# A change to a kernel

A Trainium2 kernel in raw Bass. Each change is traced through the code before it is run; then its result is given, and at the end why.

## The inputs

From the reference program:

~~~python
D_MODEL = 1024
BATCH = 1
SEQ = 256
DEPTH = 2
N_HEADS = 16
N_KV_HEADS = 4
HEAD_DIM = D_MODEL // N_HEADS
KV_GROUP = N_HEADS // N_KV_HEADS
QKV_DIM = (N_HEADS + 2 * N_KV_HEADS) * HEAD_DIM
SCALE = HEAD_DIM ** -0.5
GRID_W = 64
ROPE_THETA = 10000.0
ROPE_AXIS_DIM = HEAD_DIM // 2
Q_BLOCK = 128
WINDOW = 128
N_MIXERS = 2
N_REL_BUCKETS = 32
REL_MAX_DIST = 128
N_GROUPS = 4
EXPERTS_PER_GROUP = 4
N_EXPERTS = N_GROUPS * EXPERTS_PER_GROUP
TOP_K_IN_GROUP = 2
D_EXPERT = D_MODEL // 2
NORM_EPS = 1e-6
NEG_INF = -1e30
kernel_name = 'hybrid_axial_window_gqa_hier_moe_encoder'
_drawn_inputs = setup_inputs
def setup_inputs(seed: int = 0) -> dict:
    key = jax.random.key(seed)
    ks = jax.random.split(key, 16)
    f32 = jnp.float32
    nrm = lambda k, shape, scale: jax.random.normal(k, shape, f32) * scale
    return {
        'x': nrm(ks[0], (BATCH, SEQ, D_MODEL), 1.0),
        'ln_mix': 1.0 + nrm(ks[1], (DEPTH, D_MODEL), 0.02),
        'w_qkv': nrm(ks[2], (DEPTH, D_MODEL, QKV_DIM), D_MODEL ** -0.5),
        'q_norm': 1.0 + nrm(ks[3], (DEPTH, HEAD_DIM), 0.02),
        'k_norm': 1.0 + nrm(ks[4], (DEPTH, HEAD_DIM), 0.02),
        'w_o': nrm(ks[5], (DEPTH, N_HEADS * HEAD_DIM, D_MODEL), (N_HEADS * HEAD_DIM) ** -0.5),
        'rel_bias': nrm(ks[6], (N_HEADS, N_REL_BUCKETS), 0.5),
        'sinks': nrm(ks[7], (DEPTH // N_MIXERS, N_HEADS), 0.5),
        'ln_ffn': 1.0 + nrm(ks[8], (DEPTH, D_MODEL), 0.02),
        'w_group': nrm(ks[9], (DEPTH, D_MODEL, N_GROUPS), D_MODEL ** -0.5),
        'w_expert': nrm(ks[10], (DEPTH, D_MODEL, N_EXPERTS), D_MODEL ** -0.5),
        'w1': nrm(ks[11], (DEPTH, N_EXPERTS, D_MODEL, D_EXPERT), D_MODEL ** -0.5),
        'w3': nrm(ks[12], (DEPTH, N_EXPERTS, D_MODEL, D_EXPERT), D_MODEL ** -0.5),
        'w2': nrm(ks[13], (DEPTH, N_EXPERTS, D_EXPERT, D_MODEL), D_EXPERT ** -0.5),
    }
def setup_inputs(seed=0):
    import zlib
    import numpy as np
    out = dict(_drawn_inputs(seed))
    spreads = {}
    factors = {'ln_mix': 8.0, 'q_norm': 3.485, 'k_norm': 8.0, 'sinks': 8.0}
    for name, (base, spread) in spreads.items():
        noise = np.random.default_rng([zlib.crc32(name.encode()), seed]).standard_normal(out[name].shape)
        drawn = base * np.exp(spread * noise) if base else spread * noise
        out[name] = __import__('jax').numpy.asarray(drawn.astype(out[name].dtype))
    for name, factor in factors.items():
        out[name] = (out[name] * factor).astype(out[name].dtype)
    return out
~~~

## The kernel

This version passes the check below. Parts that the changes do not touch are left out, as marked.

~~~python
from contextlib import ExitStack
import concourse.bass as bass
import numpy as np
from concourse import mybir
F32 = mybir.dt.float32
I32 = mybir.dt.int32
ALU = mybir.AluOpType
ACT = mybir.ActivationFunctionType
AX = mybir.AxisListType.X
P = 128
D = 1024
SEQ = 256
TT = SEQ // P
KB = D // P
DEPTH = 2
# ... lines 16 to 22 left out
GROUPS, PER_GROUP = 4, 4
EXPERTS = GROUPS * PER_GROUP
DE = 512
FB = DE // P
PAIRS = EXPERTS // 2
# ... lines 28 to 31 left out
LOGITS = GROUPS + EXPERTS
REL = 2 * SEQ
STEPS = 2 * TT
SLICES = 2 * STEPS
DUOS = 2 * SLICES
def shape_constants():
    i = np.arange(P)
    ident = np.eye(P, dtype=np.float32)
    before = (i[:, None] < i[None, :]).astype(np.float32)
    slot = np.broadcast_to(np.arange(SLOTS, dtype=np.float32), (P, SLOTS))
    place_no = slot + np.float32(1.0)
    group = np.broadcast_to(np.arange(EXPERTS, dtype=np.float32) // PER_GROUP, (P, EXPERTS))
    half = HD // 4
# ... lines 45 to 49 left out
    table = np.concatenate([ident, ident[:, ::-1], before, slot, place_no, group, rope], 1).astype(np.float32)
# ... lines 51 to 61 left out
def encoder(nc, x, ln_mix, w_qkv, q_norm, k_norm, w_o, rel_bias, sinks, ln_ffn, w_group, w_expert,
            w1, w3, w2, table, spread, out):
    with ExitStack() as ctx:
        def sb(name, shape, dt=F32):
            return ctx.enter_context(nc.sbuf_tensor(name, shape, dt))
        def sem(name):
            return ctx.enter_context(nc.semaphore(name))
        x_sb = sb("x_sb", [P, TT, D])
# ... lines 70 to 74 left out
        ones = sb("ones", [P, P])
        ropet = sb("ropet", [P, 2, 2, TT, HD])
        wr = sb("wr", [P, KB, LOGITS])
        gqk = sb("gqk", [P, DEPTH, 2, HD])
        gains = sb("gains", [P, 2 * DEPTH, KB])
        next_gains = sb("next_gains", [P, DEPTH, KB])
        sink = sb("sink", [P, HEADS])
        stat = sb("stat", [P, 133])
        posm = sb("posm", [P, TT, EXPERTS])
        comb = sb("comb", [P, TT, EXPERTS])
        flag = sb("flag", [P, DEPTH], I32)
        ps = ctx.enter_context(nc.psum_tensor("ps", [P, 8, 512], F32))
# ... lines 87 to 90 left out
        before, o = consts[:, o:o + P], o + P
        slot_no, o = consts[:, o:o + SLOTS], o + SLOTS
        place_no, o = consts[:, o:o + SLOTS], o + SLOTS
        group_no, o = consts[:, o:o + EXPERTS], o + EXPERTS
# ... lines 95 to 99 left out
        def ring_w13(which, kh):
            return w13_view(ring[:, 2 * which + kh, :])
        def ring_w2(kh):
            return w2_view(ring[:, 4 + kh, :])
        wqkv = [attw[:, u, :].rearrange("p (k f) -> p k f", k=KB) for u in range(3)]
        wo = attw[:, 3:5, :].rearrange("p u f -> p (u f)").rearrange("p (b f) -> p b f", b=KB)
        def odd_w13(which, kh):
            return w13_view(attw[:, 2 * which + kh, :])
        def odd_w2(kh):
            return ring_w2(1) if kh else w2_view(attw[:, 4, :])
# ... lines 110 to 115 left out
        prob = attw[:, 1, 2048:4096].rearrange("p (b h k) -> p b h k", b=4, h=2)
# ... lines 117 to 121 left out
        mix_rows = ring[0:DEPTH * KB, 5, 0:128]
        ffn_rows = ring[0:DEPTH * KB, 5, 128:256]
# ... lines 124 to 126 left out
        SMALL = 2 * DEPTH * HD + HEADS
# ... lines 128 to 138 left out
        rt = [work[:, 3584 + 32 * n:3616 + 32 * n] for n in range(14)]
# ... lines 140 to 149 left out
        rc = stat[:, 119:127].rearrange("p (b h) -> p b h", b=4)
# ... lines 151 to 160 left out
        bias_written, out_written = sem("bias_written"), sem("out_written")
# ... lines 162 to 165 left out
                                                             sem("rstd_ready"))
        xt_done, xt_copied = sem("xt_done"), sem("xt_copied")
        qkv_done, sq_done, hms_ready, hms_log, hroot_ready = (sem("qkv_done"), sem("sq_done"), sem("hms_ready"), sem("hms_log"),
                                                              sem("hroot_ready"))
        qkn_ready, turned, turn_copied = sem("qkn_ready"), sem("turned"), sem("turn_copied")
        scored, max_ready, exp_done, rc_ready = sem("scored"), sem("max_ready"), sem("exp_done"), sem("rc_ready")
        p_ready, p1_ready = sem("p_ready"), sem("p1_ready")
# ... lines 173 to 179 stand in the diff
        dve_step, act_step = sem("dve_step"), sem("act_step")
        half_squared, base_ready, tile_log, tile_root, tile_rstd = (sem("half_squared"), sem("base_ready"), sem("tile_log"),
                                                                    sem("tile_root"), sem("tile_rstd"))
        pg0_built, wo_half_used = sem("pg0_built"), sem("wo_half_used")
        ident_landed, rows_landed, small_spread = sem("ident_landed"), sem("rows_landed"), sem("small_spread")
        next_gains_landed = sem("next_gains_landed")
        class MoeSems:
# ... lines 187 to 206 left out
        main = MoeSems("m_", 0)
        extra = [MoeSems(f"x{L}_", 1) for L in range(DEPTH)]
        extra_landed = [sem(f"extra_landed{L}") for L in range(DEPTH)]
        first_banks = (6, 1, 7, 0)
        next_banks = (0, 6, 7, 6)
        def sum_bank(tt, half):
            return (4, 2)[tt] + half
        w1v = w1.rearrange("l (q e) (p h k) f -> l q h e p k f", e=2, h=2, p=P)
        w3v = w3.rearrange("l (q e) (p h k) f -> l q h e p k f", e=2, h=2, p=P)
        w2v = w2.rearrange("l (q e) (p h k) f -> l q h e p k f", e=2, h=2, p=P)
        def duo_place(u):
            step, b = divmod(u, 4)
# ... lines 219 to 225 stand in the diff
            eng.wait_ge(flag_ready, L + 1)
            return eng.value_load(flag[0:1, L:L + 1], min_val=0, max_val=1)
        block = ctx.enter_context(nc.Block())
        @block.sync
        def _(sp):
            def load_wqkv(L, u):
                c = (NQ, 0, 512)[u]
# ... lines 233 to 236 left out
                else:
                    sp.dma_start(wqkv[u], src).then_inc(wq_landed[u - 1], 16)
            def load_wkv(L, kq):
                src = w_qkv[L].rearrange("(k p) f -> p k f", p=P)[:, 2 * kq:2 * kq + 2, NQ:NQ + 512]
                sp.dma_start(wqkv[0][:, 2 * kq:2 * kq + 2, :], src).then_inc(wkv_landed[kq], 16)
            def load_router(L):
                sp.dma_start(wr[:, :, 0:GROUPS], w_group[L].rearrange("(k p) g -> p k g", p=P)).then_inc(wr_landed, 16)
                sp.dma_start(wr[:, :, GROUPS:LOGITS], w_expert[L].rearrange("(k p) g -> p k g", p=P)).then_inc(wr_landed, 16)
            def load_wo(L, a):
                wov = w_o[L].rearrange("(a c j d) f -> c d a j f", a=2, c=2, j=4)
                for c in range(2):
                    sp.dma_start(wo[HD * c:HD * c + HD, 4 * a:4 * a + 4, :], wov[c, :, a]).then_inc(wo_landed, 16)
            def load_unit(L, pair, u, landed, dst=None):
# ... lines 250 to 252 left out
                for e in range(2):
                    sp.dma_start(dst[:, e], view[L, pair, u % 2, e]).then_inc(landed, 16)
# ... lines 255 to 260 left out
            def load_over(L, i):
                n = PAIRS * L + i
                load_pair = load_odd if i % 2 else load_even
                def load_last():
                    sp.wait_ge(main.w2_used, 3 * n + 3)
                    load_unit(L, i + 1, 5, last_landed)
                for u in range(4):
                    if (i == 2 and u == 2) or (i >= 3 and u == 1):
                        load_last()
                    if i + 2 < PAIRS:
                        sp.wait_ge(main.w13_used, 4 * n + u + 1)
                        load_pair(L, i + 2, (u,))
                if i + 2 < PAIRS:
                    sp.wait_ge(main.w2_used, 3 * n + 1)
# ... lines 275 to 278 left out
            sp.dma_start(x_sb[:, 0, :], xv[:, 0, :]).then_inc(x_landed[0], 16)
            for kq in range(4):
                load_wkv(0, kq)
            sp.dma_start(x_sb[:, 1, :], xv[:, 1, :]).then_inc(x_landed[1], 16)
            sp.dma_start(ffn_rows, ln_ffn.rearrange("l (k p) -> (l k) p", p=P)).then_inc(rows_landed, 16)
            sp.dma_start(rel_rows, rel_bias).then_inc(rows_landed, 16)
            sp.dma_start(spread_sb, spread).then_inc(spread_landed, 16)
# ... lines 286 to 290 left out
            sp.wait_ge(bias_written, 16)
            load_unit(0, 0, 5, last_landed)
            for L in range(DEPTH):
                n = PAIRS * (L + 1)
                sp.wait_ge(qkv_done, 6 * (L + 1))
                load_odd(L, 1, (2,))
                load_router(L)
                if L == 0:
                    sp.dma_start(next_gains[:, :, :], ln_ffn.rearrange("l (p k) -> p l k", p=P)).then_inc(next_gains_landed, 16)
                if L:
                    sp.wait_ge(max_ready, DUOS * (L + 1))
                    load_unit(L, 0, 5, last_landed)
                sp.wait_ge(pv_done, SLICES * (L + 1))
                load_odd(L, 1, (0, 1))
                sp.wait_ge(wo_half_used, L + 1)
                load_odd(L, 1, (3,))
                sp.wait_ge(wo_done, 4 * (L + 1))
# ... lines 308 to 310 left out
                if L + 1 < DEPTH:
                    sp.wait_ge(main.w13_used, 4 * n - 3)
                    load_wqkv(L + 1, 0)
                    sp.wait_ge(main.w13_used, 4 * n - 2)
                    load_wqkv(L + 1, 1)
                    sp.wait_ge(main.w13_used, 4 * n - 1)
                    load_wqkv(L + 1, 2)
                    sp.wait_ge(main.w13_used, 4 * n)
                    sp.wait_ge(main.w2_used, 3 * n - 2)
                    for a in range(2):
                        load_wo(L + 1, a)
                with sp.If(more_rounds(sp, L) > 0):
                    with sp.Fori(0, ROUNDS - 1) as r:
                        with sp.Fori(0, PAIRS) as i:
                            sp.wait_ge(extra[L].w2_used, r * (3 * PAIRS) + 3 * i + 1)
                            for u in range(6):
                                load_unit(L, i, u, extra_landed[L])
                    sp.wait_ge(extra[L].scattered, (ROUNDS - 1) * PAIRS)
                if L + 1 < DEPTH:
# ... lines 330 to 343 stand in the diff
            pool.dma_start(bias_dram, bias_rows).then_inc(bias_written, 16)
            def scale_probs(L, u):
                pool.wait_ge(rc_ready, DUOS * L + u + 1)
                for h in range(1 if shared(u) else 2):
                    last = pool.tensor_scalar(prob[:, u % 4, h, :], prob[:, u % 4, h, :], rc[:, u % 4, h:h + 1], None, ALU.mult)
                last.then_inc(p_ready, 1)
            def load_bias(u):
                b = u % 4
                tt, h = duo_place(u)
                if u >= 4:
                    pool.wait_ge(max_ready, DUOS + u - 3)
# ... lines 355 to 357 left out
            for u in range(DUOS):
                scale_probs(0, u)
            pool.wait_ge(bias_written, 16)
            pool.wait_ge(qkv_done, 6 * (DEPTH - 1) + 1)
            for u in range(4):
                load_bias(u)
            for u in range(DUOS):
                if u + 4 < DUOS:
# ... lines 366 to 368 left out
        def _(act):
            act.dma_start(ident, table[:, 0:P]).then_inc(ident_landed, 16)
            act.dma_start(mix_rows, ln_mix.rearrange("l (k p) -> (l k) p", p=P)).then_inc(turn_landed, 16)
            for n, row in enumerate((q_norm, k_norm)):
                act.dma_start(small_rows[:, P * n:P * n + P].rearrange("p (l d) -> p l d", l=DEPTH),
                              row.unsqueeze(0)).then_inc(small_landed, 16)
            act.dma_start(small_rows[:, 2 * P:SMALL], sinks).then_inc(small_landed, 16)
            act.dma_start(consts[:, P:TABLE], table[:, P:TABLE]).then_inc(table_landed, 16)
            def square_x(L):
                for tt in range(TT):
# ... lines 379 to 386 stand in the diff
                                   accum_out=ssq[:, tt:tt + 1]).then_inc(squared, 1)
                act.wait_ge(ms_ready, L + 1)
                act.activation(log, ms, ACT.Ln).then_inc(ms_log, 1)
                act.wait_ge(ms_log, L + 1)
                act.activation(root, log, ACT.Exp, scale=-0.5).then_inc(root_ready, 1)
            def square_tile(L, tt):
                n = TT * L + tt
                for half in range(2):
                    part = x_sb[:, tt, 512 * half:512 * half + 512]
# ... lines 396 to 407 left out
                    act.copy(ps[:, sum_bank(tt, half), :], part).then_inc(seeded, 1)
            def scale_tile(L, tt):
# ... lines 410 to 413 left out
                bank = sum_bank(tt, 0)
                seeds = ps[:, bank:bank + 2, :].rearrange("p h f -> p (h f)").rearrange("p (q k) -> p k q", k=KB)
                act.activation(x_sb[:, tt, :].rearrange("p (k q) -> p k q", k=KB), seeds, ACT.Copy,
                               scale=rstd[:, tt:tt + 1]).then_inc(x_scaled, 1)
            for L in range(DEPTH):
# ... lines 419 to 432 left out
                def copy_k():
                    act.wait_ge(turned, 5 * L + 1)
                    act.copy(kT.rearrange("p a t -> p (a t)"), ps[:, 6, :]).then_inc(turn_copied, 1)
                def copy_q(n):
                    a, tt = divmod(n, 2)
                    act.wait_ge(turned, 5 * L + 2 + n)
                    act.copy(qT[:, a, tt].rearrange("p j q -> p (j q)"),
                             ps[:, (7, 6, 4, 5)[n], :]).then_inc(turn_copied, 1)
                def exps(u):
                    act.wait_ge(max_ready, DUOS * L + u + 1)
                    if u >= 4:
                        act.wait_ge(pt_done, DUOS * L + u - 3)
                    tt, h0 = duo_place(u)
                    for h in range(2):
                        src, scale = ((ps[:, u % 4, 256 * h:256 * h + 256], q_scale[:, tt, h0 + h:h0 + h + 1]) if L == 0 else
                                      (prob[:, u % 4, h, :], 1.0))
                        last = act.activation(prob[:, u % 4, h, :], src, ACT.Exp, bias=nb[:, u % 2, h:h + 1],
# ... lines 450 to 454 left out
                def copy_probs(u):
                    v, c = divmod(u, 2)
                    act.wait_ge(pt_done, DUOS * L + u + 1)
                    if v >= 2:
                        act.wait_ge(pv_done, SLICES * L + v - 1)
                    act.copy(pT[v % 2][:, c],
                             ps[:, 6, :].rearrange("p (t q) -> p t q", t=TT)).then_inc(pt_copied, 1)
                for g in range(4):
                    square_heads(g)
                    if g == 3:
                        copy_k()
                    inverse_head_rms(g)
                    if L == 0 and g == 1:
                        act.wait_ge(bias_made, 1)
                        act.copy(bias_rows, ps[0:HEADS, 3, 0:REL]).then_inc(bias_copied, 1)
                copy_q(0)
                exps(0)
# ... lines 472 to 479 stand in the diff
                for u in range(4, DUOS):
                    if u == 7:
                        copy_q(2)
                    copy_probs(u - 2)
                    if u == 10:
                        copy_q(3)
                    exps(u)
# ... lines 487 to 490 left out
                copy_probs(DUOS - 2)
                copy_probs(DUOS - 1)
# ... lines 493 to 495 left out
                for n in range(2):
                    act.wait_ge(exp_in, 2 * L + n + 1)
                    if n == 0:
                        act.activation(rt[8][:, 0:TT * GROUPS], rt[8][:, 0:TT * GROUPS], ACT.Exp).then_inc(exp_out, 1)
                    else:
                        act.activation(rt[9][:, 0:TT], rt[9][:, 0:TT], ACT.Exp).then_inc(exp_out, 1)
                def moe_pair(m, R, i, last=False):
# ... lines 503 to 506 left out
                    for kh in range(2):
                        act.wait_ge(m.ht_done, 2 * n + kh + 1)
                        act.copy(hT[:, 2 * kh:2 * kh + 2, :].rearrange("p k s -> p (k s)"),
                                 ps[:, 6 + kh, 0:2 * P]).then_inc(m.ht_copied, 1)
                    act.wait_ge(m.pc_turned, n + 1)
                    act.copy(pcT, ps[:, 1, 0:P]).then_inc(m.pct_copied, 1)
                    for half in range(2):
# ... lines 514 to 517 left out
                        for e in range(2):
                            to, of = SLOTS * (2 + e), SLOTS * (2 * e + 1)
                            ins = act.copy(y_sb[to:to + SLOTS, 512 * half:512 * half + 512], ps[of:of + SLOTS, half, :])
                        if last and half == 0:
                            ins.then_inc(m.y1_half, 1)
                    ins.then_inc(m.y1_copied, 1)
                with act.Fori(0, PAIRS - 1) as i:
                    moe_pair(main, L, i)
                moe_pair(main, L, PAIRS - 1, last=True)
                with act.If(more_rounds(act, L) > 0):
                    with act.Fori(0, ROUNDS - 1) as r:
                        with act.Fori(0, PAIRS - 1) as i:
# ... lines 530 to 535 stand in the diff
                    act.wait_ge(main.scattered, PAIRS * (L + 1))
                    act.copy(x_sb[:, 1, 512:D], ps[:, sum_bank(1, 1), :]).then_inc(moe_out_act, 1)
        @block.vector
        def _(dve):
            steps = [0]
            def step(ins):
                steps[0] += 1
                ins.then_inc(dve_step, 1)
                dve.wait_ge(dve_step, steps[0])
            dve.memset(ones[:, :], 1.0)
            dve.memset(rel_t[BUCKETS:BUCKETS + 1, :], NEG).then_inc(consts_set, 1)
            dve.wait_ge(gains_turned, 1)
            dve.tensor_copy(gains[:, 0:DEPTH, :].rearrange("p n k -> p (n k)"), ps[:, 0, 0:DEPTH * KB]).then_inc(gains_ready, 1)
            dve.wait_ge(gains_ready, 1)
            def copy_small():
                dve.wait_ge(small_spread, 1)
                dve.tensor_copy(gqk.rearrange("p l w d -> p w l d"),
                                ps[:, 2, 0:2 * P].rearrange("p (w l d) -> p w l d", w=2, l=DEPTH))
                step(dve.tensor_copy(sink[:, :], ps[:, 2, 2 * P:SMALL]))
            def copy_rows():
                dve.wait_ge(gains_turned, 2)
                dve.tensor_copy(gains[:, DEPTH:2 * DEPTH, :].rearrange("p n k -> p (n k)"), ps[:, 3, 0:DEPTH * KB])
# ... lines 558 to 571 left out
            def mean_square(L):
                dve.wait_ge(squared, TT * (L + 1))
                dve.tensor_scalar(ms, ssq, 1.0 / D, EPS, ALU.mult, ALU.add).then_inc(ms_ready, 1)
            def inverse_rms(L):
# ... lines 576 to 578 left out
                dve.scalar_tensor_tensor(rstd, near, 1.5, root, ALU.add, ALU.mult).then_inc(rstd_ready, 1)
                dve.wait_ge(rstd_ready, L + 1)
            def start_mean_square(L, tt):
                n = TT * L + tt
                dve.wait_ge(half_squared, 2 * n + 1)
                dve.tensor_scalar(base[:, tt:tt + 1], first_sum[:, tt:tt + 1], 1.0 / D, EPS, ALU.mult, ALU.add).then_inc(base_ready, 1)
            def tile_inverse_rms(L, tt):
# ... lines 586 to 589 left out
                dve.scalar_tensor_tensor(at(ms), at(second_sum), 1.0 / D, at(base), ALU.mult, ALU.add)
# ... lines 591 to 593 left out
                dve.scalar_tensor_tensor(at(rstd), at(near), 1.5, at(root), ALU.add, ALU.mult).then_inc(tile_rstd, 1)
                dve.wait_ge(tile_rstd, n + 1)
            def copy_xt(L, tt):
                for kh in range(2):
                    dve.wait_ge(xt_done, 8 * L + 2 * tt + kh + 1)
                    g = gains[:, L, 4 * kh:4 * kh + 4].unsqueeze(2).broadcast_to([P, 4, P])
                    dve.tensor_tensor(xT[:, 4 * kh:4 * kh + 4, P * tt:P * tt + P],
                                      ps[:, 4 + 2 * tt + kh, :].rearrange("p (k q) -> p k q", k=4), g,
                                      ALU.mult).then_inc(xt_copied, 1)
            def copy_xr(L, tt, kh):
                dve.wait_ge(xt_done, 8 * L + 4 + 2 * tt + kh + 1)
                g = gains[:, L + DEPTH, 4 * kh:4 * kh + 4].unsqueeze(2).broadcast_to([P, 4, P])
                dve.tensor_tensor(xr[tt][:, 4 * kh:4 * kh + 4, :],
                                  ps[:, 6 * tt + kh, :].rearrange("p (k q) -> p k q", k=4), g, ALU.mult).then_inc(xt_copied, 1)
            def head_norm(L, g, only=None):
# ... lines 609 to 621 left out
                def mean_squares():
                    dve.wait_ge(sq_done, 6 * L + g + 1)
                    step(dve.tensor_reduce(hs[:, 0:nh], sq[:, 0:w].rearrange("p (h d) -> p h d", h=nh), AX, ALU.add))
                    dve.tensor_scalar(hm[:, 0:nh], hs[:, 0:nh], ms_r2[:, tt:tt + 1], EPS, ALU.mult, ALU.add).then_inc(hms_ready, 1)
# ... lines 626 to 636 left out
                def add_rotated():
                    if part and slot >= 2:
                        dve.wait_ge(turned, 5 * L + slot)
                    dve.tensor_tensor(dst, shaped(t1), shaped(t2), ALU.add).then_inc(qkn_ready, 1)
                def inverse_norms():
# ... lines 642 to 644 left out
                    step(dve.scalar_tensor_tensor(hn[:, 0:nh], hn[:, 0:nh], 1.5, hr[:, 0:nh], ALU.add, ALU.mult))
# ... lines 646 to 662 left out
                for n, do in enumerate(parts):
# ... lines 664 to 676 left out
            def duo_max(L, u):
                bank = ps[:, u % 4, :].rearrange("p (h k) -> p h k", h=2)
                dve.wait_ge(scored, DUOS * L + u + 1)
                if L == 0:
                    step(dve.tensor_reduce(mx[:, u % 2, :], bank, AX, ALU.max))
# ... lines 682 to 688 left out
                if u >= 4:
                    dve.wait_ge(pt_done, DUOS * L + u - 3)
                for h in range(2):
                    ins = dve.tensor_tensor_reduce(prob[:, b, h, :], bank[:, h, :], bias_sb[b][:, h, :], SCALE,
                                                   sink[:, h0 + h:h0 + h + 1], ALU.add, ALU.max, mx[:, u % 2, h:h + 1])
                step(ins)
                dve.tensor_scalar(nb[:, u % 2, :], mx[:, u % 2, :], -1.0, None, ALU.mult).then_inc(max_ready, 1)
            def invert_sum(L, u):
                dve.wait_ge(exp_done, DUOS * L + u + 1)
                total = sm[:, u % 2, :]
                if L == 1:
                    step(dve.tensor_tensor(rs[:, u % 2, :], total, se[:, u % 2, :], ALU.add))
                    total = rs[:, u % 2, :]
# ... lines 702 to 711 stand in the diff
                if s == 0:
                    dve.wait_ge(qkv_done, 6 * (L + 1))
                dve.tensor_copy(oT[:, 4 * a:4 * a + 4, P * tt:P * tt + P],
# ... lines 715 to 722 stand in the diff
            at_e = top_at[:, 8 * TT:16 * TT].rearrange("p (t w) -> p t w", t=TT)
# ... lines 724 to 737 stand in the diff
                dve.wait_ge(sel_ready, TT * L + tt + 1)
            def place(L, tt):
                dve.wait_ge(pos_done, TT * L + tt + 1)
                step(dve.scalar_tensor_tensor(posm[:, tt, :], ps[:, 0, 64 + E * tt:64 + E * tt + E], 1.0, sel[:, tt, :], ALU.add, ALU.mult))
                places = place_no.unsqueeze(1).broadcast_to([P, PER_GROUP, SLOTS])
# ... lines 743 to 748 stand in the diff
            def weigh_choice_in(L):
                dve.tensor_tensor(eg, lg8[:, :, 0:GROUPS], top_g[:, :, 0:1].broadcast_to([P, TT, GROUPS]), ALU.subtract)
                dve.tensor_tensor(e12.unsqueeze(2), top_e[:, :, 1:2], top_e[:, :, 0:1], ALU.subtract)
                step(dve.tensor_tensor(oh2, sel, oh1, ALU.subtract))
                step(dve.tensor_tensor(eg, eg, rstd.unsqueeze(2).broadcast_to([P, TT, GROUPS]), ALU.mult))
                dve.tensor_tensor(e12, e12, rstd, ALU.mult).then_inc(exp_in, 2)
                dve.wait_ge(exp_in, 2 * L + 2)
            def weigh_choice(L):
                dve.wait_ge(exp_out, 2 * L + 2)
                dve.tensor_scalar(second_w, e12, 1.0, None, ALU.add)
                step(dve.tensor_reduce(sum_g, eg, AX, ALU.add))
# ... lines 760 to 762 left out
                dve.tensor_tensor(oh1, oh1, first_w.unsqueeze(2).broadcast_to([P, TT, E]), ALU.mult)
                step(dve.tensor_tensor(oh2, oh2, second_w.unsqueeze(2).broadcast_to([P, TT, E]), ALU.mult))
                step(dve.tensor_tensor(comb[:, :, :], oh1[:, :, :], oh2[:, :, :], ALU.add))
            def experts(t, n, count):
                return t[:, :, n:n + count] if isinstance(n, int) else t[:, :, bass.ds(n, count)]
            def spread_over(t, n, count):
                return experts(t, n, count).unsqueeze(3).broadcast_to([P, TT, count, SLOTS])
# ... lines 770 to 776 left out
            def copy_gathered(L, m, G, q, bank):
                dve.wait_ge(m.gathered, QUARTERS * G + q + 1)
                g = next_gains[:, L, 2 * q:2 * q + 2].unsqueeze(2).broadcast_to([P, 2, 2 * P])
                dve.tensor_tensor(xg[:, 2 * q:2 * q + 2, :], ps[:, bank, :].rearrange("p (k c) -> p k c", k=2), g,
                                  ALU.mult).then_inc(m.xg_copied, 1)
            def moe_pair(L, m, R, i, group, j, first=False, last=False):
                n = PAIRS * R + i
                G = GROUPS * R + group
                if not first:
                    dve.wait_ge(m.pc_turned, n)
                dve.wait_ge(m.pg_built, (GROUPS + m.credit) * R + group + m.credit + 1)
# ... lines 788 to 794 left out
                for kh in range(2):
                    part = slice(2 * kh, 2 * kh + 2)
                    dve.tensor_tensor(h[:, part], h[:, part], ps[:, 7, :].rearrange("p (q k) -> p k q", k=FB)[:, part],
                                      ALU.mult).then_inc(m.h_ready, 1)
                if j and not last:
                    for q in range(QUARTERS):
                        copy_gathered(L, m, G + 1, q, next_banks[q])
# ... lines 802 to 812 left out
            def first_group(L, m, R):
                dve.wait_ge(next_gains_landed, 16)
                for q, bank in enumerate(first_banks):
                    copy_gathered(L, m, GROUPS * R, q, bank)
            def moe_round(L, m, R, first):
                moe_pair(L, m, R, 0, 0, 0, first=first)
                with dve.Fori(0, GROUPS - 1) as g:
                    moe_pair(L, m, R, 2 * g + 1, g, 1)
                    moe_pair(L, m, R, 2 * g + 2, g + 1, 0)
                moe_pair(L, m, R, PAIRS - 1, GROUPS - 1, 1, last=True)
            for L in range(DEPTH):
# ... lines 824 to 833 left out
                if L == 0:
                    make_rotary_tables()
                    copy_rows()
                else:
                    step(dve.tensor_tensor(gqk[:, L, 1, :], gqk[:, L, 1, :], gqk[:, L, 0, :], ALU.mult))
                for g in range(4):
                    head_norm(L, g)
# ... lines 841 to 854 stand in the diff
                duo_max(L, 10)
                duo_max(L, 11)
                invert_sum(L, 10)
                head_norm(L, 5, 3)
                for u in range(11, DUOS - 1):
                    duo_max(L, u + 1)
                    invert_sum(L, u)
                    if u == 11 or u == 14:
                        copy_o(L, 1 if u == 11 else 2)
                invert_sum(L, DUOS - 1)
                def add_attention(n):
                    tt, half = divmod(n, 2)
                    dve.wait_ge(wo_done, 4 * L + n + 1)
                    xs = x_sb[:, tt, 512 * half:512 * half + 512]
                    dve.tensor_tensor(xs, xs, ps[:, sum_bank(tt, half), :], ALU.add).then_inc(attn_added, 1)
# ... lines 870 to 872 left out
                dve.memset(lg8, NEG)
# ... lines 874 to 877 left out
                choose(L, 0)
                add_attention(2)
                place(L, 0)
                start_mean_square(L, 1)
                copy_xr(L, 1, 0)
                add_attention(3)
                copy_xr(L, 1, 1)
# ... lines 885 to 892 stand in the diff
                with dve.If(more_rounds(dve, L) > 0):
                    m = extra[L]
                    dve.wait_ge(main.scattered, PAIRS * (L + 1))
                    with dve.Fori(0, ROUNDS - 1) as r:
                        dve.tensor_scalar(posm[:, :, :], posm[:, :, :], -float(SLOTS), None, ALU.add).then_inc(m.pg_built, 1)
                        dve.wait_ge(m.pg_built, (GROUPS + 1) * r + 1)
                        build_gather(m, 0)
                        first_group(L, m, r)
                        moe_round(L, m, r, True)
# ... lines 902 to 909 stand in the diff
        @block.tensor
        def _(pe):
            def turn_x(L, tt, khs=range(2)):
                if L == 0:
# ... lines 914 to 920 stand in the diff
                    last.then_inc(xt_done, 1)
            def turn_added(L, tt, kh):
                pe.wait_ge(attn_added, 4 * L + 2 * tt + kh + 1)
                for k in range(4):
                    c = (4 * kh + k) * P
                    last = pe.transpose(ps[:, 6 * tt + kh, P * k:P * k + P], x_sb[:, tt, c:c + P], ident)
                last.then_inc(xt_done, 1)
            def stay_awake(count, place=None):
# ... lines 929 to 935 stand in the diff
            pe.wait_ge(turn_landed, 16)
            pe.transpose(ps[:, 0, 0:ng], mix_rows, ident[0:ng, 0:ng]).then_inc(gains_turned, 1)
            turn_x(0, 0, [1])
            stay_awake(2)
            def spread_small():
                pe.wait_ge(consts_set, 1)
                pe.wait_ge(small_landed, 48)
                pe.matmul(ps[:, 2, 0:SMALL], ones[0:1, :], small_rows, start=True, stop=True).then_inc(small_spread, 1)
# ... lines 944 to 953 left out
            for L in range(DEPTH):
# ... lines 955 to 988 left out
                def scores(v):
# ... lines 990 to 993 left out
                    else:
                        pe.wait_ge(exp_done if L == 0 else max_ready, DUOS * L + 2 * v - 2)
# ... lines 996 to 1005 left out
                def turn_probs(u):
                    if shared(u):
                        pe.wait_ge(p1_ready, shared_before(L, u + 1))
                    else:
                        pe.wait_ge(p_ready, DUOS * L + u + 1)
                    if u:
                        pe.wait_ge(pt_copied, DUOS * L + u)
                    else:
                        pe.wait_ge(turn_copied, 5 * L + 3)
                    for h in (1, 0):
                        if shared(u) and h == 0:
                            pe.wait_ge(p_ready, DUOS * L + u + 1)
                        for t in range(TT):
                            q0 = 256 * t + P * h
                            last = pe.transpose(ps[:, 6, q0:q0 + P], prob[:, u % 4, h, P * t:P * t + P], order)
                    last.then_inc(pt_done, 1)
                def weigh(v):
                    s, jj = divmod(v, 2)
                    a = s // 2
                    pe.wait_ge(pt_copied, DUOS * L + 2 * v + 2)
# ... lines 1026 to 1034 left out
                def project(n, bs):
                    tt, half = divmod(n, 2)
                    if bs[0] == 0:
# ... lines 1038 to 1041 left out
                        else:
                            pe.wait_ge(exp_done if L == 0 else max_ready, DUOS * (L + 1))
# ... lines 1044 to 1106 left out
                def logits(tt, ks):
                    for k in ks:
                        if k % 4 == 0:
                            pe.wait_ge(xt_copied, 8 * L + 5 + 2 * tt + k // 4)
                        last = pe.matmul(ps[:, 0, LOGITS * tt:LOGITS * tt + LOGITS], xr[tt][:, k, :], wr[:, k, :],
                                         start=(k == 0), stop=(k == KB - 1))
                    if ks[-1] == KB - 1:
                        last.then_inc(logits_done, 1)
# ... lines 1115 to 1123 stand in the diff
                turn_added(L, 0, 0)
                turn_added(L, 0, 1)
                project(2, range(2, 4))
                project(3, range(0, 4))
                pe.wait_ge(wr_landed, 32 * (L + 1))
                logits(0, range(KB))
                project(2, range(4, 8))
# ... lines 1131 to 1136 left out
                def gather(m, q, bank, tiles=range(TT)):
                    room = ps[:, bank, :].rearrange("p (k e t s) -> p k e t s", k=2, e=PER_GROUP, t=TT)
                    for k in range(2):
                        c = (2 * q + k) * P
                        for tt in tiles:
                            last = pe.matmul(room[:, k, :, tt, :], x_sb[:, tt, c:c + P],
# ... lines 1143 to 1145 left out
                def scatter(m, n, final=False):
                    for half in range(2):
# ... lines 1148 to 1153 left out
                        for tt in range(TT):
                            rows = slice(2 * SLOTS * tt, 2 * SLOTS * tt + 2 * SLOTS)
                            last = pe.matmul(ps[:, sum_bank(tt, half), :], pcT[rows, :], y_sb[rows, 512 * half:512 * half + 512],
# ... lines 1157 to 1159 left out
                            elif final and half == 0:
                                last.then_inc(half_summed, 1)
                    last.then_inc(m.scattered, 1)
                def moe_pair(m, R, i, group, j, built, landed, w13=ring_w13, w2=ring_w2, first=False, last_pair=False):
                    n = PAIRS * R + i
                    G = GROUPS * R + group
# ... lines 1166 to 1200 left out
                    def down(kh, half):
                        for k in range(2 * kh, 2 * kh + 2):
                            for e in range(2):
                                last = pe.matmul(ps[64 * e:64 * e + 64, half, :],
                                                 hT[:, k, 64 * e:64 * e + 64],
                                                 w2(kh)[:, e, k % 2, 512 * half:512 * half + 512],
# ... lines 1207 to 1225 left out
                def first_group(m, L):
                    for q, bank in enumerate(first_banks):
                        if q == QUARTERS - 1:
                            pe.wait_ge(flag_ready, L + 1)
                        gather(m, q, bank)
                def moe_round(m, R, built, even_has, odd_has, odd_w13, odd_w2):
                    moe_pair(m, R, 0, 0, 0, built, even_has(0, 0), first=True)
                    with pe.Fori(0, GROUPS - 1) as g:
                        moe_pair(m, R, 2 * g + 1, g, 1, g + built, odd_has(2 * g + 1, g), odd_w13, odd_w2)
                        moe_pair(m, R, 2 * g + 2, g + 1, 0, g + built + 1, even_has(2 * g + 2, g + 1))
                    moe_pair(m, R, PAIRS - 1, GROUPS - 1, 1, built + GROUPS - 1, odd_has(PAIRS - 1, GROUPS - 1), odd_w13, odd_w2,
# ... lines 1237 to 1239 left out
                for q in range(2):
                    gather(main, q, first_banks[q], [0])
                logits(1, range(4, 8))
                gather(main, 2, first_banks[2], [0])
                unused = ps[:, first_banks[2], :].rearrange("p (k e t s) -> p k e t s", k=2, e=PER_GROUP, t=TT)[:, 0, :, 1, :]
                stay_awake(7, unused)
                rank(1)
                stay_awake(3, unused)
                pe.wait_ge(main.pg_built, GROUPS * L + 1)
# ... lines 1249 to 1254 stand in the diff
                b0 = PAIRS * L
                def even_has(i, half_i):
                    return lambda u: pe.wait_ge(*((even_landed[u], 32 * half_i + 32 * (PAIRS // 2 * L + 1)) if u < 5 else
                                                  (last_landed, 32 * i + 32 * (b0 + 1))))
                def odd_has(i, half_i):
                    return lambda u: pe.wait_ge(*((odd_landed[u], 32 * half_i + 32 * (PAIRS // 2 * L + 1)) if u < 5 else
                                                  (last_landed, 32 * i + 32 * (b0 + 1))))
                moe_round(main, L, GROUPS * L + 1, even_has, odd_has, odd_w13, odd_w2)
                scatter(main, PAIRS * (L + 1), final=True)
# ... lines 1264 to 1266 left out
            def rounds_of(L):
                m = extra[L]
                pe.transpose(ps[:, 7, 0:P], ident, ident).then_inc(m.w2_used, 1)
                with pe.Fori(0, ROUNDS - 1) as r:
                    has = lambda i, half_i: (lambda u: pe.wait_ge(extra_landed[L], 192 * PAIRS * r + 192 * i + 192))
                    built = (GROUPS + 1) * r + 2
                    pe.wait_ge(m.pg_built, built)
                    first_group(m, L)
# ... lines 1275 to 1277 left out
            for L in range(DEPTH):
# ... lines 1279 to 1297 left out
~~~

## The check

Each version is built for the chip and then run in the instruction-level simulator with its race detector on. The run must end, and the outputs must be finite and agree with the reference within bounds. A version can fail by a data race, a semaphore race, a deadlock, NaN or inf, wrong values, a read of memory that it has not written, or a refusal by the build. The simulator fills memory that was never written with NaN and refuses most reads of bytes that still belong to an earlier tile.

## Change 1, to the kernel above

~~~diff
--- before.py
+++ after.py
@@ -173,7 +173,7 @@
         pt_done, pt_copied, pv_done, o_copied = sem("pt_done"), sem("pt_copied"), sem("pv_done"), sem("o_copied")
         wo_done, attn_added = sem("wo_done"), sem("attn_added")
         logits_done, exp_in, exp_out, sel_ready = sem("logits_done"), sem("exp_in"), sem("exp_out"), sem("sel_ready")
-        pos_done, routed, flag_ready = sem("pos_done"), sem("routed"), sem("flag_ready")
+        pos_done, counts_done, routed, flag_ready = sem("pos_done"), sem("counts_done"), sem("routed"), sem("flag_ready")
         tile_summed, half_summed = sem("tile_summed"), sem("half_summed")
         seeded, x_scaled = sem("seeded"), sem("x_scaled")
         moe_out_dve, moe_out_act = sem("moe_out_dve"), sem("moe_out_act")
@@ -219,7 +219,7 @@
             a, tt = divmod(step, 2)
             return tt, 8 * a + 4 * (b % 2) + 2 * (b // 2)
         def shared(u):
-            return u < 4 or u == 8 or u >= 10
+            return u < 4 or u >= 8
         def shared_before(L, u):
             return sum(shared(n) for n in range(DUOS)) * L + sum(shared(n) for n in range(u))
         def more_rounds(eng, L):
@@ -330,14 +330,12 @@
                     load_even(L + 1, 0, range(3))
                     sp.wait_ge(bias_landed[3], 16)
                     load_even(L + 1, 0, range(3, 5))
-            for n, (tt, half) in enumerate(((0, 0), (1, 0), (0, 1), (1, 1))):
-                if n == 2:
-                    sp.wait_ge(moe_out_act, 2 * DEPTH - 1)
-                else:
-                    sp.wait_ge(moe_out_dve, 2 * DEPTH - 1 + (0, 1, 1, 2)[n])
-                sp.dma_start(out[0, P * tt:P * tt + P, 512 * half:512 * half + 512],
-                             x_sb[:, tt, 512 * half:512 * half + 512]).then_inc(out_written, 16)
-            sp.wait_ge(out_written, 16 * 2 * TT)
+            for half in range(2):
+                sp.wait_ge(moe_out_dve, DEPTH + half)
+                sp.wait_ge(moe_out_act, 3 * DEPTH - 2 + half)
+                cols = slice(512 * half, 512 * half + 512)
+                sp.dma_start(out.rearrange("b (t p) d -> p (b t) d", p=P)[:, :, cols], x_sb[:, :, cols]).then_inc(out_written, 16)
+            sp.wait_ge(out_written, 16 * 2)
         @block.gpsimd
         def _(pool):
             pool.wait_ge(bias_copied, 1)
@@ -379,8 +377,8 @@
                     if L == 0:
                         act.wait_ge(x_landed[tt], 16)
                     else:
-                        act.wait_ge(moe_out_dve, 2 * L)
-                        act.wait_ge(moe_out_act, 2 * L)
+                        act.wait_ge(moe_out_dve, L)
+                        act.wait_ge(moe_out_act, 3 * L)
                     if tt:
                         act.wait_ge(squared, TT * L + tt)
                     act.activation(square_dump, x_sb[:, tt, :], ACT.Square,
@@ -472,8 +470,8 @@
                 copy_q(1)
                 exps(1)
                 exps(2)
+                copy_probs(0)
                 square_heads(4)
-                copy_probs(0)
                 exps(3)
                 copy_probs(1)
                 inverse_head_rms(4)
@@ -530,6 +528,8 @@
                             moe_pair(extra[L], r, i)
                         moe_pair(extra[L], r, PAIRS - 1, last=True)
                     act.wait_ge(extra[L].scattered, (ROUNDS - 1) * PAIRS)
+                act.wait_ge(half_summed, L + 1)
+                act.copy(x_sb[:, 1, 0:512], ps[:, sum_bank(1, 0), :]).then_inc(moe_out_act, 1)
                 act.wait_ge(tile_summed, 2 * L + 2)
                 act.copy(x_sb[:, 0, 512:D], ps[:, sum_bank(0, 1), :]).then_inc(moe_out_act, 1)
                 if L + 1 < DEPTH:
@@ -702,10 +702,12 @@
                 if u >= 4:
                     dve.wait_ge(p_ready, DUOS * L + u - 3)
                 dve.reciprocal(rc[:, u % 4, :], total).then_inc(rc_ready, 1)
-                if shared(u):
-                    dve.wait_ge(rc_ready, DUOS * L + u + 1)
-                    dve.tensor_scalar(prob[:, u % 4, 1, :], prob[:, u % 4, 1, :], rc[:, u % 4, 1:2], None,
-                                      ALU.mult).then_inc(p1_ready, 1)
+                if shared(u) and u != 9:
+                    scale_second(L, u)
+            def scale_second(L, u):
+                dve.wait_ge(rc_ready, DUOS * L + u + 1)
+                dve.tensor_scalar(prob[:, u % 4, 1, :], prob[:, u % 4, 1, :], rc[:, u % 4, 1:2], None,
+                                  ALU.mult).then_inc(p1_ready, 1)
             def copy_o(L, s):
                 a, tt = divmod(s, 2)
                 dve.wait_ge(pv_done, SLICES * L + 2 * s + 2)
@@ -715,8 +717,7 @@
                                 ps[:, 7, :].rearrange("p (j q) -> p j q", j=4)).then_inc(o_copied, 1)
             E = EXPERTS
             by_tile = lambda n, w: rt[n][:, 0:TT * w].rearrange("p (t w) -> p t w", t=TT)
-            lg8, top_g, le, off, lm, top_e = (by_tile(0, 8), by_tile(1, 8), by_tile(2, E), by_tile(3, E), by_tile(4, E),
-                                              by_tile(5, 8))
+            lg8, top_g, off, lm, top_e = by_tile(0, 8), by_tile(1, 8), by_tile(3, E), by_tile(4, E), by_tile(5, 8)
             oh1, sel, eg, e12 = by_tile(6, E), by_tile(7, E), by_tile(8, GROUPS), rt[9][:, 0:TT]
             oh2, sum_g, first_w, second_w, oh_sum = by_tile(10, E), rt[11][:, 0:TT], rt[12][:, 0:TT], rt[12][:, 8:8 + TT], rt[13][:, 0:E]
             at_g = top_at[:, 0:8 * TT].rearrange("p (t w) -> p t w", t=TT)
@@ -724,14 +725,13 @@
             def choose(L, tt):
                 logit = ps[:, 0, LOGITS * tt:LOGITS * tt + LOGITS]
                 dve.wait_ge(logits_done, TT * L + tt + 1)
-                dve.tensor_copy(lg8[:, tt, 0:GROUPS], logit[:, 0:GROUPS])
-                step(dve.tensor_copy(le[:, tt, :], logit[:, GROUPS:LOGITS]))
+                step(dve.tensor_copy(lg8[:, tt, 0:GROUPS], logit[:, 0:GROUPS]))
                 for vals, top, at in ((lg8, top_g, at_g), (lm, top_e, at_e)):
                     step(dve.max(top[:, tt, :], vals[:, tt, :]))
                     step(dve.max_index(at[:, tt, :], top[:, tt, :], vals[:, tt, :]))
                     if vals is lg8:
                         step(dve.tensor_scalar(off[:, tt, :], group_no, at[:, tt, 0:1], NEG, ALU.not_equal, ALU.mult))
-                        step(dve.tensor_tensor(lm[:, tt, :], le[:, tt, :], off[:, tt, :], ALU.add))
+                        step(dve.tensor_tensor(lm[:, tt, :], logit[:, GROUPS:LOGITS], off[:, tt, :], ALU.add))
                 step(dve.tensor_scalar(oh1[:, tt, :], slot_no[:, 0:E], at_e[:, tt, 0:1], None, ALU.is_equal))
                 dve.scalar_tensor_tensor(sel[:, tt, :], slot_no[:, 0:E], at_e[:, tt, 1:2], oh1[:, tt, :],
                                          ALU.is_equal, ALU.add).then_inc(sel_ready, 1)
@@ -743,6 +743,7 @@
                 dve.tensor_tensor(pg[:, tt], places, posm[:, tt, 0:PER_GROUP].unsqueeze(2).broadcast_to([P, PER_GROUP, SLOTS]),
                                   ALU.is_equal).then_inc(main.pg_built if tt else pg0_built, 1)
             def see_overflow(L):
+                dve.wait_ge(counts_done, L + 1)
                 step(dve.tensor_reduce(sum_g[:, 0:1], ps[:, 0, 64 + TT * E:64 + 2 * TT * E], AX, ALU.max))
                 dve.tensor_scalar(flag[:, L:L + 1], sum_g[:, 0:1], float(SLOTS), None, ALU.is_gt).then_inc(flag_ready, 1)
                 dve.wait_ge(flag_ready, L + 1)
@@ -841,14 +842,16 @@
                 for v in range(5):
                     duo_max(L, 2 * v)
                     duo_max(L, 2 * v + 1)
+                    invert_sum(L, 2 * v)
                     if v in (1, 4):
                         head_norm(L, 4 + v // 4, 0)
-                    invert_sum(L, 2 * v)
                     if v in (2, 4):
                         head_norm(L, 3 + v // 2, 1)
                     invert_sum(L, 2 * v + 1)
                     if v in (2, 4):
                         head_norm(L, 3 + v // 2, 2)
+                    if v == 4:
+                        scale_second(L, 9)
                     if v == 3:
                         copy_o(L, 0)
                         head_norm(L, 4, 3)
@@ -885,8 +888,11 @@
                 tile_inverse_rms(L, 1)
                 choose(L, 1)
                 place(L, 1)
-                see_overflow(L)
-                first_group(L, main, L)
+                dve.wait_ge(next_gains_landed, 16)
+                for q, bank in enumerate(first_banks):
+                    copy_gathered(L, main, GROUPS * L, q, bank)
+                    if q == 0:
+                        see_overflow(L)
                 weigh_choice_in(L)
                 weigh_choice(L)
                 moe_round(L, main, L, L == 0)
@@ -902,8 +908,6 @@
                         dve.wait_ge(m.scattered, PAIRS * r + PAIRS)
                 dve.wait_ge(tile_summed, 2 * L + 1)
                 dve.tensor_copy(x_sb[:, 0, 0:512], ps[:, sum_bank(0, 0), :]).then_inc(moe_out_dve, 1)
-                dve.wait_ge(half_summed, L + 1)
-                dve.tensor_copy(x_sb[:, 1, 0:512], ps[:, sum_bank(1, 0), :]).then_inc(moe_out_dve, 1)
                 if L + 1 == DEPTH:
                     dve.wait_ge(main.scattered, PAIRS * (L + 1))
                     dve.tensor_copy(x_sb[:, 1, 512:D], ps[:, sum_bank(1, 1), :]).then_inc(moe_out_dve, 1)
@@ -914,7 +918,10 @@
                     pe.wait_ge(x_landed[tt], 16)
                 for kh in khs:
                     if L:
-                        pe.wait_ge(moe_out_act if kh else moe_out_dve, 2 * L - 1 + tt)
+                        if tt == kh == 0:
+                            pe.wait_ge(moe_out_dve, L)
+                        else:
+                            pe.wait_ge(moe_out_act, 3 * L - 2 + (kh if tt == 0 else 2 * kh))
                     for k in range(4):
                         c = (4 * kh + k) * P
                         last = pe.transpose(ps[:, 4 + 2 * tt + kh, P * k:P * k + P], x_sb[:, tt, c:c + P], ident)
@@ -929,7 +936,7 @@
                 for _ in range(count):
                     pe.matmul(ps[:, 7, 0:P] if place is None else place, ones[:, :], ones[:, :], start=True, stop=True)
             pe.wait_ge(consts_set, 1)
-            stay_awake(8)
+            stay_awake(9)
             pe.wait_ge(ident_landed, 16)
             ng = DEPTH * KB
             turn_x(0, 0, [0])
@@ -1115,9 +1122,11 @@
                 def rank(tt):
                     pe.wait_ge(sel_ready, TT * L + tt + 1)
                     row = rt[7][:, EXPERTS * tt:EXPERTS * tt + EXPERTS]
-                    for o, counted in ((64, before), (64 + TT * EXPERTS, ones[:, :])):
-                        last = pe.matmul(ps[:, 0, o + EXPERTS * tt:o + EXPERTS * tt + EXPERTS], counted, row, start=True, stop=True)
-                    last.then_inc(pos_done, 1)
+                    pe.matmul(ps[:, 0, 64 + EXPERTS * tt:64 + EXPERTS * tt + EXPERTS], before, row,
+                              start=True, stop=True).then_inc(pos_done, 1)
+                def count():
+                    pe.matmul(ps[:, 0, 64 + TT * EXPERTS:64 + 2 * TT * EXPERTS], ones[:, :], rt[7][:, 0:TT * EXPERTS],
+                              start=True, stop=True).then_inc(counts_done, 1)
                 project(1, range(4, 8))
                 weigh(SLICES - 1)
                 project(2, range(0, 2))
@@ -1249,6 +1258,8 @@
                 pe.wait_ge(x_scaled, TT * (L + 1))
                 for q in range(3):
                     gather(main, q, first_banks[q], [1])
+                    if q == 0:
+                        count()
                 pe.wait_ge(flag_ready, L + 1)
                 gather(main, 3, first_banks[3])
                 pe.wait_ge(seeded, 2 * TT * (L + 1))
~~~

### Trace

1. Hunks in order.
- New semaphore `counts_done`.
- `shared(u)` now includes u = 9 (`p1_ready`, `p_ready`, `prob`).
- SP output: two DMAs by column half; waits on `moe_out_dve`, `moe_out_act`; `out_written` to 32.
- `square_x` waits become `moe_out_dve >= L`, `moe_out_act >= 3L`.
- ACT: `copy_probs(0)` moves before `square_heads(4)`.
- ACT takes over the copy of `x_sb[:, 1, 0:512]` from bank `sum_bank(1, 0)` = 2.
- `scale_second` is split out; u = 9 is deferred.
- `le` is dropped; `lm` reads logits from bank 0.
- `see_overflow` waits on `counts_done`.
- DVE: `invert_sum(L, 2v)` earlier; `scale_second(L, 9)` added.
- DVE: `first_group` inlined, `see_overflow` after q = 0.
- DVE copy of tile 1, half 0 removed with its `half_summed` wait.
- `turn_x` waits renumbered.
- `stay_awake(9)`.
- `rank` keeps one matmul; `count()` writes bank 0, columns 96:128, after gather q = 0.

2. `moe_out` counts. Layer 0: DVE increments once (0,0); ACT increments for (1,0)=1, (0,1)=2, (1,1)=3. Layer 1: ACT (1,0)=4, (0,1)=5; DVE (0,0)=2, (1,1)=3. SP half 0 waits DVE ≥ 2 and ACT ≥ 4: tiles (0,0), (1,0). Half 1 waits DVE ≥ 3 and ACT ≥ 5: (1,1), (0,1). Both match. `square_x(1)` waits DVE ≥ 1, ACT ≥ 3: all four quarters of layer 0.

3. `turn_x` at L = 1, base `3 * L - 2` = 1. (tt 0, kh 0): DVE ≥ 1. (0,1): `kh` = 1 gives 2, the (0,1) copy. (1,0): `2 * kh` = 0 gives 1, the (1,0) copy. (1,1): 3. Each value names the right copy.

4. ACT's new read of bank 2. It follows `act.wait_ge(half_summed, L + 1)`, incremented on the final scatter's half 0 matmul. Can PE still be writing bank 2? After half 0 the scatter writes banks 5 and 3. DVE reads bank 4 at that time, ACT then bank 5 after `tile_summed`. Could the wait order hang? `half_summed` comes from half 0 and `tile_summed` ≥ 2L+2 from half 1, both from PE; ACT has finished its `moe_pair` work by then. The lines where the final scatter waits are left out. The later PE overwrite of bank 2 in layer 1 sits behind `turn_x(1, ..)` waits on ACT counts 1 to 3.

5. `shared` and `p1_ready`. DUOS = 16. Shared set: 0–3, 8–15, twelve per layer. DVE increments in order u = 0,1,2,3, 8 (in `invert_sum(L, 8)`), 9 (`scale_second(L, 9)` at v = 4), then 10 onward after the loop. `turn_probs(9)` waits `shared_before(L, 10)` = 12L + 6, the sixth increment, which is u = 9. Pool now scales only h = 0 for u = 9. Slot `prob[:, 1]` is next written for u = 13 behind `pt_done >= DUOS * L + 10`, after `turn_probs(9)`. `rc[:, 1]` is rewritten in `invert_sum(13)`, later on DVE, after `exp_done` for 13, which rests on that same `pt_done`. The deferred read is covered.

6. Does deferring u = 9 hang? Between `invert_sum(L, 9)` and `scale_second(L, 9)` stands `head_norm(L, 5, 2)`, whose part list is left out. On ACT, `copy_probs(9)` comes at u = 11, after `copy_q(3)` at u = 10. `copy_q(3)` waits `turned >= 5L + 5`, which needs the `qkn_ready` of head norm 5; `head_norm(L, 5, 3)` follows `invert_sum(L, 10)`, which needs `exps(10)`, issued after `copy_q(3)`. That would be a cycle if part 3 produced `qkn_ready`; the same order stands unchanged in the passing code, so part 3 cannot be what `turned` needs there. `scale_second(L, 9)` adds a wait only on `rc_ready` from DVE's own reciprocal.

7. Reordered `invert_sum(L, 2v)`. v = 1: `invert_sum(2)` waits `exp_done` ≥ 3; ACT order is `exps(2)`, `copy_probs(0)`, `square_heads(4)`, so `exps(2)` needs nothing from `head_norm(4, 0)`. `copy_probs(0)` waits `pt_done` ≥ 1, resting on `invert_sum(0)` at v = 0. v = 4: `invert_sum(8)` needs `exps(8)`, preceded by `copy_probs(6)`, `copy_q(2)`; these rest on head norm 4 and u ≤ 6. Where `square_heads(5)` and `inverse_head_rms(5)` stand is not printed. No cycle appears in the printed lines.

8. `choose` reading bank 0 later. `lm` takes one PSUM input and one SBUF input, which the Trainium skill, "PSUM — Partial Sum Buffer", allows for VectorE. Does PE write bank 0 meanwhile? For tt = 0, `rank(0)` waits `sel_ready`, which follows the stepped `lm` write. `logits(1, ..)` waits `xt_copied` ≥ 8L+7, from `copy_xr(L, 1, 0)`, issued after `choose(L, 0)` and `place(L, 0)`. For tt = 1, `rank(1)` waits `sel_ready`. The reads finish before each write.

9. `count()` writes `ps[:, 0, 96:128]`. Suspicion: a collision with `place(L, 1)` reading columns 80:96. PE passes `pe.wait_ge(main.pg_built, GROUPS * L + 1)` first; `place(L, 1)` increments it after its stepped read. Its operand `rt[7][:, 0:32]` is `sel` for both tiles, covered by the `sel_ready` waits in `rank`. `start=True` clears bits of bank 0, where no group is open; both logits groups closed earlier. Output: 32 columns, per-tile counts, the same layout as before.

10. `see_overflow` reads bank 0 after `counts_done >= L + 1`. PE meanwhile gathers into banks 1 and 7, then waits `flag_ready` before `gather(main, 3, first_banks[3])` into bank 0. Hang check: DVE `copy_gathered` q = 0 needs `gathered` from gather q = 0 tile 1, then `counts_done`, both issued before PE's `flag_ready` wait; q = 3 follows the flag. `weigh_choice` writes `sum_g` after the `flag_ready` wait. In the old order `see_overflow` preceded `copy_gathered` q = 0; nothing else depended on that.

11. `stay_awake(9)` adds one matmul into bank 7 before any reader. The output AP is `[128, 2, 512]` on both sides, each element named once.

12. Weighing. Every renumbered wait matches its increment, and the printed lines show no cycle. The remaining risk lies in unprinted attention ordering (steps 6, 7). The riskiest new access is `count()` into bank 0, closed by `pe.wait_ge(main.pg_built, GROUPS * L + 1)` before it and `dve.wait_ge(counts_done, L + 1)` after it. The forecast is a pass.

Verdict before the run: it passes the check (chance of passing: 77 in 100).

### Result

The version passed the check. It also gave the right result on a Trainium2 chip.

## Why change 1 passed

A near version failed with a data race:

~~~text
PsumBankConflict: PSUM bank conflict (core 0): DVE READ(ps) and the earlier PE WRITE(ps) both use PSUM bank 0, partitions 0-31, and nothing orders them: the earlier instruction is PE instruction #274 and engine DVE is only synchronized with PE instructions through #273.
Prior Instruction I-3412 :  PE Matmult out=[dt.float32@ps_set+96:[[4096, 128], [1, 16]]] in=[dt.float32@work_set+3808:[[4096, 128], [1, 16]], dt.float32@ones_set:[[128, 128], [1, 128]]] start_tensor_calc=True stop_tensor_calc=True tile_size=(128, 128) tile_position=(0, 0)  update:S[counts_done]++1
[cut]
~~~

From that version to this one:

~~~diff
--- before.py
+++ after.py
@@ -744,5 +744,5 @@
                                   ALU.is_equal).then_inc(main.pg_built if tt else pg0_built, 1)
             def see_overflow(L):
-                dve.wait_ge(counts_done, TT * (L + 1))
+                dve.wait_ge(counts_done, L + 1)
                 step(dve.tensor_reduce(sum_g[:, 0:1], ps[:, 0, 64 + TT * E:64 + 2 * TT * E], AX, ALU.max))
                 dve.tensor_scalar(flag[:, L:L + 1], sum_g[:, 0:1], float(SLOTS), None, ALU.is_gt).then_inc(flag_ready, 1)
@@ -889,6 +889,9 @@
                 choose(L, 1)
                 place(L, 1)
-                see_overflow(L)
-                first_group(L, main, L)
+                dve.wait_ge(next_gains_landed, 16)
+                for q, bank in enumerate(first_banks):
+                    copy_gathered(L, main, GROUPS * L, q, bank)
+                    if q == 0:
+                        see_overflow(L)
                 weigh_choice_in(L)
                 weigh_choice(L)
@@ -1120,7 +1123,9 @@
                     pe.wait_ge(sel_ready, TT * L + tt + 1)
                     row = rt[7][:, EXPERTS * tt:EXPERTS * tt + EXPERTS]
-                    for o, counted, done in ((64, before, pos_done), (64 + TT * EXPERTS, ones[:, :], counts_done)):
-                        pe.matmul(ps[:, 0, o + EXPERTS * tt:o + EXPERTS * tt + EXPERTS], counted, row,
-                                  start=True, stop=True).then_inc(done, 1)
+                    pe.matmul(ps[:, 0, 64 + EXPERTS * tt:64 + EXPERTS * tt + EXPERTS], before, row,
+                              start=True, stop=True).then_inc(pos_done, 1)
+                def count():
+                    pe.matmul(ps[:, 0, 64 + TT * EXPERTS:64 + 2 * TT * EXPERTS], ones[:, :], rt[7][:, 0:TT * EXPERTS],
+                              start=True, stop=True).then_inc(counts_done, 1)
                 project(1, range(4, 8))
                 weigh(SLICES - 1)
@@ -1254,4 +1259,6 @@
                 for q in range(3):
                     gather(main, q, first_banks[q], [1])
+                    if q == 0:
+                        count()
                 pe.wait_ge(flag_ready, L + 1)
                 gather(main, 3, first_banks[3])
~~~

The risk was PSUM bank 0, which PE writes while DVE reads positions from it. The Trainium skill, "PSUM — Partial Sum Buffer", states the rule: two engines on one bank and quadrant collide even at disjoint columns. The message applies the same rule.

In the near version `rank` incremented `pos_done` on the `before` matmul and then issued the count matmul into the same bank. The message names that second matmul: `ps_set+96`, 16 columns, input `work_set+3808` (3584 + 32 × 7, `rt[7]` for tile 0), updating `counts_done`. DVE was synchronized through #273 only. The reader is cut from the message; it is likely `place(L, 0)`, which waits on `pos_done` alone and reads columns 64:80.

The original kernel was protected by `last.then_inc(pos_done, 1)` on the last of both matmuls.

Here `rank` ends with the matmul that increments `pos_done`. `count()` writes columns 96:128 only after `pe.wait_ge(main.pg_built, GROUPS * L + 1)`. `place(L, 1)` increments `pg_built` after its stepped read of 80:96, and `place(L, 0)` stands earlier on DVE. `see_overflow` reads behind `dve.wait_ge(counts_done, L + 1)`, one increment per layer, and the gather into bank 0 waits on `flag_ready`. The near version on a chip: not run.

The trace in hindsight. Step 9 decided it: it suspected `count()` colliding with `place` in bank 0, the kind of pair behind the near version's failure, and closed it with the `pg_built` wait. Step 10 closed the read side. The counts in steps 2, 3, 5 and 8 recompute as written.

Step 4 rested on left-out lines for the source of `tile_summed` and the later overwrite of bank 2. Step 6 guessed what `turned` needs and closed on unchanged order. Step 7 lacked the place of `square_heads(5)`. Step 9 assumed four `pg_built` increments per layer, with `build_gather` unprinted. The run ended clean, which settles the hang doubts of steps 6 and 7.

To carry over. When matmuls that shared one completion increment into a PSUM bank are split or moved, check each reader of that bank and quadrant on another engine, whatever its columns: its wait must cover every earlier matmul there, and each later matmul there must wait for the read to finish.
